# A change to a kernel

A Trainium2 kernel in Tile for eight cores. Each change is traced through the code before it is run; then its result is given, and at the end why.

## The inputs

From the reference program:

~~~python
D_MODEL = 1024
BATCH = 1
SEQ = 2048
DEPTH = 1
GRID_W = 64
CTX_LEN = 256
HEAD_DIM = 64
D_MIX = D_MODEL
A_WIDTH = D_MIX // 4
B_WIDTH = 3 * D_MIX // 8
C_WIDTH = D_MIX - A_WIDTH - B_WIDTH
A_BLOCKS = A_WIDTH // HEAD_DIM
B_HEADS = B_WIDTH // HEAD_DIM
C_HEADS = C_WIDTH // HEAD_DIM
CONV_W = 4
CONV_PAD_LEFT = 2
LRU_C = 8.0
GLA_RANK = 16
GLA_TAU = 16.0
CHUNK = 64
D_FF = 4 * D_MODEL
POS_BASE = 10000.0
EPS = 1e-6
SPLIT_SIZES = [A_WIDTH] * 2 + [B_WIDTH] * 4 + [GLA_RANK] + [C_WIDTH] * 4 + [C_HEADS] * 4
D_IN = sum(SPLIT_SIZES)
kernel_name = "hybrid_rglru_gla_mlstm_dit"
_drawn_inputs = setup_float32
def setup_float32(seed: int = 0) -> dict:
    key = jax.random.key(0)
    ks = jax.random.split(key, 24)
    def nrm(k, shape, s):
        return s * jax.random.normal(k, shape, jnp.float32)
    x = nrm(ks[0], (BATCH, SEQ, D_MODEL), 1.0)
    c = nrm(ks[1], (BATCH, D_MODEL), 1.0)
    ctx = nrm(ks[2], (BATCH, CTX_LEN, D_MODEL), 1.0)
    c_ctx = nrm(ks[3], (D_MODEL,), 1.0)
    ada_w = nrm(ks[4], (DEPTH, D_MODEL, 6 * D_MODEL), D_MODEL ** -0.5)
    ada_b = nrm(ks[5], (DEPTH, 6 * D_MODEL), 0.01)
    norm1_g = 1.0 + nrm(ks[6], (DEPTH, D_MODEL), 0.02)
    norm2_g = 1.0 + nrm(ks[7], (DEPTH, D_MODEL), 0.02)
    w_in = nrm(ks[8], (DEPTH, D_MODEL, D_IN), D_MODEL ** -0.5)
    conv_w = nrm(ks[9], (DEPTH, CONV_W, A_WIDTH), CONV_W ** -0.5)
    conv_b = nrm(ks[10], (DEPTH, A_WIDTH), 0.01)
    lru_gate_w = nrm(ks[11], (DEPTH, 2, 2, A_BLOCKS, HEAD_DIM, HEAD_DIM), HEAD_DIM ** -0.5)
    lru_gate_b = nrm(ks[12], (DEPTH, 2, 2, A_WIDTH), 0.01)
    p = jax.random.uniform(ks[13], (DEPTH, 2, A_WIDTH), jnp.float32, 0.9, 0.999)
    lru_lambda = jnp.log(p) - jnp.log1p(-p)
    gla_w2 = nrm(ks[14], (DEPTH, 2, GLA_RANK, B_WIDTH), GLA_RANK ** -0.5)
    gla_b2 = 2.0 + nrm(ks[15], (DEPTH, 2, B_WIDTH), 0.1)
    i_bias = nrm(ks[16], (DEPTH, 2, C_HEADS), 0.1)
    f_bias = jnp.linspace(3.0, 6.0, C_HEADS, dtype=jnp.float32) + nrm(ks[17], (DEPTH, 2, C_HEADS), 0.1)
    mlstm_gate_b = jnp.stack([i_bias, f_bias], axis=2)
    head_norm_g = 1.0 + nrm(ks[18], (DEPTH, D_MIX), 0.02)
    w_out = nrm(ks[19], (DEPTH, D_MIX, D_MODEL), D_MIX ** -0.5)
    mlp_w1 = nrm(ks[20], (DEPTH, D_MODEL, D_FF), D_MODEL ** -0.5)
    mlp_w2 = nrm(ks[21], (DEPTH, D_FF, D_MODEL), D_FF ** -0.5)
    final_g = 1.0 + nrm(ks[22], (D_MODEL,), 0.02)
    return {"x": x, "c": c, "ctx": ctx, "c_ctx": c_ctx, "ada_w": ada_w, "ada_b": ada_b,
            "norm1_g": norm1_g, "norm2_g": norm2_g, "w_in": w_in, "conv_w": conv_w, "conv_b": conv_b,
            "lru_gate_w": lru_gate_w, "lru_gate_b": lru_gate_b, "lru_lambda": lru_lambda,
            "gla_w2": gla_w2, "gla_b2": gla_b2, "mlstm_gate_b": mlstm_gate_b, "head_norm_g": head_norm_g,
            "w_out": w_out, "mlp_w1": mlp_w1, "mlp_w2": mlp_w2, "final_g": final_g}
def setup_float32(seed=0):
    import zlib
    import numpy as np
    out = dict(_drawn_inputs(seed))
    spreads = {}
    factors = {'ada_b': 2.709,
     'norm1_g': 3.212,
     'norm2_g': 11.104,
     'conv_b': 8.0,
     'lru_gate_b': 51.105,
     'head_norm_g': 22.028,
     'final_g': 8.161}
    for name, (base, spread) in spreads.items():
        noise = np.random.default_rng([zlib.crc32(name.encode()), seed]).standard_normal(out[name].shape)
        drawn = base * np.exp(spread * noise) if base else spread * noise
        out[name] = __import__('jax').numpy.asarray(drawn.astype(out[name].dtype))
    for name, factor in factors.items():
        out[name] = (out[name] * factor).astype(out[name].dtype)
    return out
def setup_inputs():
    return {k: jnp.asarray(v).astype(jnp.bfloat16) for k, v in setup_float32(0).items()}
~~~

## The kernel

This version passes the check below. Parts that the changes do not touch are left out, as marked.

~~~python
import math
import numpy as np
import ml_dtypes
import concourse.bass as bass
from concourse import mybir
from concourse.replica_groups import get_cc_xor_peer_info
BF = mybir.dt.bfloat16
F32 = mybir.dt.float32
AF = mybir.ActivationFunctionType
ALU = mybir.AluOpType
AX = mybir.AxisListType
GROUPS = [list(range(8))]
NPBF = ml_dtypes.bfloat16
NT = 294
L0 = 2
C0 = 261
LR = 290
EPS = 1e-6
def input_shard_spec():
    s = ("core_a", "core_b", "hbm")
    return {"ada_w": (None, None, s), "ada_b": (None, s)}
def _consts():
# ... lines 23 to 32 left out
    def tab(idx):
        a = (np.float32(idx) * freqs).astype(np.float32)
        return np.concatenate([np.sin(a), np.cos(a)]).astype(np.float32)
    def hl(v):
        hi = v.astype(NPBF).astype(np.float32)
        return hi, v - hi
# ... lines 39 to 93 left out
def kernel(tc, ins, outs):
    nc = tc.nc
    V, A, T, G = nc.vector, nc.scalar, nc.tensor, nc.gpsimd
    out = outs[0]
    cbn, co, cfn, fo, rtn, pcn = _consts()
    cb_d = [nc.inline_tensor(x, name="cst_bf%d" % i) for i, x in enumerate(cbn)]
# ... lines 100 to 102 left out
    pid = nc.sync.partition_id()
    def dma(o, i):
        nc.sync.dma_start(out=o, in_=i)
    def dmaa(o, i):
        nc.scalar.dma_start(out=o, in_=i)
    def tt(o, a, b, op, e=V):
        e.tensor_tensor(out=o, in0=a, in1=b, op=op)
    def ts(o, a, s1, s2, op0, op1=None, e=V):
        if op1 is None:
            e.tensor_scalar(out=o, in0=a, scalar1=s1, scalar2=None, op0=op0)
        else:
            e.tensor_scalar(out=o, in0=a, scalar1=s1, scalar2=s2, op0=op0, op1=op1)
    def stt(o, a, s, b, op0, op1):
        V.scalar_tensor_tensor(out=o, in0=a, scalar=s, in1=b, op0=op0, op1=op1)
    tanhs = []
    NOSYNC = mybir.DependencyInfo(mybir.DependencyClass.NoSync, mybir.DependencyReason.DATA)
    def act(o, i, f, bias=0.0, scale=1.0, accum=None):
        kw = {} if accum is None else dict(accum_out=accum)
        x = A.activation(o, i, f, bias=bias, scale=scale, **kw)
        if f == AF.Tanh:
            tanhs.append(x)
    def mm(o, l, r, st, sp):
        T.matmul(o, lhsT=l, rhs=r, start=st, stop=sp)
    with tc.sbuf_pool(name="w", bufs=1) as W, tc.sbuf_pool(name="s", bufs=1) as P, \
            tc.psum_pool(name="ps", bufs=4) as PS, \
            tc.psum_pool(name="pp", bufs=4) as PJ:
        def ps(shape, dt=F32):
            return PS.tile(shape, dt, name="ps", tag="ps")
        def pj(shape, dt=F32):
            return PJ.tile(shape, dt, name="pj", tag="pj")
        def table(i):
            return A.add_instruction(mybir.InstLoadActFuncSet(
                act_func_set_id=i, name=nc.get_next_instruction_name(), engine=mybir.EngineType.Activation))
        table(6)
        vecs = P.tile([32, 128], BF, name="vecs")
        vecs2 = P.tile([64, 128], BF, name="vecs2")
        V.memset(vecs[:], 0.0)
        V.memset(vecs2[:], 0.0)
        VR = {}
        vn = [0, 0]
        def vec(key, ap, n, g=1):
            VR[key] = (g, vn[g])
            dma((vecs, vecs2)[g][vn[g]:vn[g] + n, :], ap)
            vn[g] += n
        cbt = [P.tile([128, x.shape[1]], BF, name="cb%d" % i) for i, x in enumerate(cbn)]
        def C(k, rows=128):
            g, o, n = co[k]
            return cbt[g][0:rows, o:o + n]
        def wt(i, shape, nm):
            return W.tile(shape, BF, name=nm, tag="a%d" % i)
        vec("c", ins["c"][0].rearrange("(j p) -> j p", p=128), 8, 0)
        vec("cc", ins["c_ctx"].rearrange("(j p) -> j p", p=128), 8, 0)
        vec("adab", ins["ada_b"][0].rearrange("(j p) -> j p", p=128), 6, 0)
        dma(cbt[0][:], cb_d[0][:, :])
        rt = P.tile([12, 512], BF, name="rt", tag="lf")
        dma(rt[:], rt_d[bass.ds(pid, 1), :, :].squeeze(0))
        dma(cbt[1][:], cb_d[1][:, :])
        xb = wt(4, [128, 2, 1024], "xb")
        x3b = wt(5, [38, 1024], "x3b")
        dma(x3b[2:34, :], ins["ctx"][0, bass.ds(pid * 32, 32), :])
        dma(x3b[0:2, :], ins["ctx"][0, bass.ds((pid * 32 + 254) % 256, 2), :])
        dma(x3b[34:35, :], ins["ctx"][0, bass.ds((pid * 32 + 32) % 256, 1), :])
        dma(x3b[35:37, :], ins["x"][0, bass.ds((pid * 256 + 2046) % 2048, 2), :])
        dma(x3b[37:38, :], ins["x"][0, bass.ds((pid * 256 + 256) % 2048, 1), :])
        for t in range(2):
            dma(xb[:, t, :], ins["x"][0, bass.ds(pid * 256 + t * 128, 128), :])
        adaw = [wt(6, [128, 8, 384], "adaw0"), wt(7, [128, 8, 384], "adaw1")]
        ada_src = ins["ada_w"][0].rearrange("(j p) n -> p j n", p=128)
# ... lines 171 to 174 left out
        wsm = W.tile([128, 8, 40], BF, name="wsm")
        dma(wsm[:, :, 0:16], win[:, :, 2048:2064])
        dma(wsm[:, :, 16:40], win[:, :, 3600:3624])
        w2p = P.tile([32, 2, 384], BF, name="w2p", tag="w2p")
# ... lines 179 to 181 left out
        gbb = P.tile([128, 1], BF, name="gbb")
# ... lines 183 to 193 left out
        pc = P.tile([128, 40], F32, name="pc")
        cf = P.tile([128, cfn.shape[1]], F32, name="cf")
        def CF(k):
            o, n = fo[k]
            return cf[:, o:o + n]
        mine = P.tile([128, 6, 2], F32, name="mine")
        gbias = P.tile([128, 1], F32, name="gbias")
        onecol = P.tile([128, 1], F32, name="onecol")
        V.memset(onecol[:], 1.0)
        epsc = P.tile([128, 1], F32, name="epsc")
        V.memset(epsc[:], EPS)
        tiny = P.tile([128, 1], F32, name="tiny")
        V.memset(tiny[:], 1e-30)
        def rstd_of(ss, n, shape):
            r = P.tile(shape, F32, name="rstd", tag="rstd%d" % shape[1], bufs=2)
            act(r[:], ss, AF.Ln, bias=epsc[0:shape[0]], scale=1.0 / n)
            act(r[:], r[:], AF.Exp, scale=-0.5)
            return r
        vf = P.tile([128, 96], F32, name="vf")
        def vecT(g):
            vv, n = (vecs, vecs2)[g], (32, 64)[g]
            pv = ps([128, 128], BF)
            T.transpose(pv[:, 0:n], vv[:], C("ident")[0:n, 0:n])
            V.tensor_copy(vf[:, 32 * g:32 * g + n], pv[:, 0:n])
        vecT(0)
        def VF(k, n):
            g, o = VR[k]
            return vf[:, 32 * g + o:32 * g + o + n]
        cact = P.tile([128, 2, 8], BF, name="cact")
        ce = P.tile([128, 16], F32, name="ce")
# ... lines 224 to 227 left out
        hT = P.tile([128, 8, NT], BF, name="hT", tag="hT")
        x32 = P.tile([128, 2, 1024], F32, name="x32")
        pts, xfs, xns = {}, {}, {}
        for t in (2, 0, 1):
            n = 38 if t == 2 else 128
            src = x3b[:] if t == 2 else xb[:, t, :]
            if t == 2:
                x3f = P.tile([38, 1024], F32, name="x3f", tag="q1")
# ... lines 236 to 252 left out
        for t in (2, 0, 1):
            n = 38 if t == 2 else 128
            xf = xfs[t]
            ss = P.tile([128, 1], F32, name="ss", tag="ss", bufs=2)
            junk = P.tile([128, 1024], BF, name="junk", tag="junk")
            act(junk[0:n, :], xf, AF.Square, accum=ss[0:n])
            r = rstd_of(ss[0:n], 1024, [n, 1])
            xn = P.tile([128, 1024], BF, name="xn", tag="t2k", bufs=3)
# ... lines 261 to 269 left out
        mods = P.tile([128, 8, 12], F32, name="mods")
        with tc.collective(replica_groups=GROUPS, shared_outs=[mods[:]], sems=1) as cc:
            (r,) = cc.sems
            inc = cc.remote_dma_broadcast_einops(
                mods[:], mine[:].rearrange("p a b -> p (a b)"), remote_sem=r, repeat="R p f -> S p R f")
            cc.wait_inc(r, inc, acquire=[mods[:]])
        for x in (cf, cbt[2], pc):
            V.tensor_copy(x[0:1, 0:1], mine[0:1, 0, 0:1])
# ... lines 278 to 280 left out
        selp = P.tile([128, 12, 64], BF, name="selp")
        G.tensor_copy(selp[:], C("oh").unsqueeze(2).to_broadcast([128, 12, 64]))
        selpf = P.tile([128, 12, 64], F32, name="selpf", tag="Y")
# ... lines 284 to 294 left out
        wg = P.tile([128, 8, 128], BF, name="wg")
        V.memset(wg[:], 0.0)
        lgw = ins["lru_gate_w"][0].rearrange("d g (t hh) i e -> hh i (d g t) e", hh=2)
        for hh in range(2):
# ... lines 299 to 303 left out
        def mod(m, v):
            return modv[:, m * 8:(m + 1) * 8, v]
        vecT(1)
        s1 = P.tile([128, 2, 8], F32, name="s1")
        h1 = P.tile([128, 2, 8], F32, name="h1")
# ... lines 309 to 311 left out
        s2 = P.tile([128, 8], F32, name="s2")
        stt(s2[:], mod(4, 0), 1.0, VF("n2", 8), ALU.add, ALU.mult)
        for t in (2, 0, 1):
            pt = pts[t]
            if t == 2:
                def bc(x, m):
                    return x.unsqueeze(2).to_broadcast([128, 8, m])
                for (o, a, m, v) in ((259, 0, 35, 1), (0, 35, 2, 0), (258, 37, 1, 0)):
                    tmp = P.tile([128, 8, 35], F32, name="htmp", tag="htmp", bufs=1)
# ... lines 321 to 329 left out
        def bcast_mods():
            gsrc = P.tile([128, 16], BF, name="gsrc")
            for i, m in enumerate((2, 5)):
                V.tensor_copy(gsrc[:, 8 * i:8 * i + 8], mod(m, 0))
            pg = ps([16, 128], BF)
            T.transpose(pg[:], gsrc[:], C("ident"))
            grow = P.tile([16, 128], BF, name="grow")
            V.tensor_copy(grow[:], pg[:])
            res = []
            for i, tag in enumerate(("tr", "g2b")):
                gb = P.tile([128, 1024], BF, name="gb%d" % i, tag=tag)
                for hf in range(2):
                    pg = ps([128, 512])
                    for j4 in range(4):
                        j = i * 8 + hf * 4 + j4
                        mm(pg[:, j4 * 128:(j4 + 1) * 128], C("ident")[0:16, j:j + 1].to_broadcast([16, 128]), grow[:], True, True)
                    A.copy(gb[:, hf * 512:(hf + 1) * 512], pg[:])
                res.append(gb)
            return res
        sp = P.tile([128, 4], F32, name="sp")
        spt = P.tile([128, 4], F32, name="spt")
        act(spt[:], VF("lam", 4), AF.Abs)
        act(spt[:], spt[:], AF.Exp, scale=-1.0)
        act(spt[:], spt[:], AF.Ln, bias=onecol[:])
        stt(sp[:], VF("lam", 4), 0.0, spt[:], ALU.min, ALU.subtract)
        ts(sp[:], sp[:], -4.0, None, ALU.mult)
        nsp = P.tile([128, 4], F32, name="nsp")
        ts(nsp[:], sp[:], -1.0, None, ALU.mult)
        dgc = P.tile([128, 8, 128], BF, name="dgc", tag="t2k", bufs=3)
        for j in range(8):
            ts(dgc[:, j, :], C("ident"), VF("cw", 8)[:, j:j + 1], None, ALU.mult)
        V.tensor_copy(gbias[:], gbb[:])
        ts(gbias[0:32, :], CF("ident")[0:32, 22:23], gbias[0:32, :], None, ALU.add)
        wm = P.tile([128, 8, 128], BF, name="wm", tag="qi")
        V.memset(wm[:], 0.0)
        for (o, a, n) in ((6, 0, 16), (64, 16, 6), (96, 22, 6), (0, 28, 6), (32, 34, 6)):
            V.tensor_copy(wm[:, :, o:o + n], wsm[:, :, a:a + n])
        NF = 291
        def projT(w, a, c0=L0, n=NF):
            p = pj([128, 512])
            for k in range(8):
                mm(p[:, 0:n], w[:, k, a:a + 128], hT[:, k, c0:c0 + n], k == 0, k == 7)
            return p
        CT = C0 - L0
        pmisc = projT(wm, 0)
        mrow = P.tile([128, 288], F32, name="mrow")
        act(mrow[:, 0:256], pmisc[:, 0:256], AF.Identity, bias=gbias[:])
        act(mrow[:, 256:288], pmisc[:, CT:CT + 32], AF.Identity, bias=gbias[:])
        lrb = P.tile([32, 288], BF, name="lrb")
        V.tensor_copy(lrb[:], mrow[0:32, :])
        msg2 = P.tile([128, 36], F32, name="msg2")
        R = 38
        lf = P.tile([R, 288], F32, name="lf", tag="lf")
        lt = P.tile([R, 288], F32, name="lt", tag="lt")
# ... lines 384 to 387 left out
        Fc = P.tile([R, 288], F32, name="Fc")
# ... lines 389 to 392 left out
        gs = P.tile([R, 288], F32, name="gs")
        tt(gs[:], mrow[64:64 + R, :], Fc[:], ALU.subtract)
        gmx = P.tile([R, 2], F32, name="gmx")
        V.reduce_max(gmx[:, 0:1], gs[:, 0:256], axis=AX.X)
        V.reduce_max(gmx[:, 1:2], gs[:, 256:288], axis=AX.X)
        st = P.tile([R, 4], F32, name="st")
# ... lines 399 to 409 left out
        ngm = P.tile([R, 2], F32, name="ngm")
        ts(ngm[:], gmx[:], -1.0, None, ALU.mult)
        ee = P.tile([R, 288], BF, name="ee")
# ... lines 413 to 418 left out
        eeT = P.tile([128, 3, R], BF, name="eeT")
# ... lines 420 to 424 left out
        gT = P.tile([128, 2, R], F32, name="gT")
        V.tensor_copy(gT[:], pg[:, :, 0:R])
        mid = P.tile([128, 6, 2], F32, name="mid")
        strt = P.tile([128, 6], F32, name="strt")
        endd = P.tile([128, 6], F32, name="endd")
        cend = P.tile([128, 6], F32, name="cend")
        cst = P.tile([128, 6], F32, name="cst")
        cend16 = P.tile([128, 6], F32, name="cend16")
        eq = P.tile([128, 6, 256], BF, name="eq", tag="eq")
        ek = P.tile([128, 6, 256], BF, name="ek", tag="ek")
        ekc = P.tile([128, 6, 32], BF, name="ekc")
        for d in range(2):
            la = P.tile([128, 3, LR], F32, name="la", tag="la")
            Pc = P.tile([128, 3, LR], F32, name="Pc", tag="Pc")
            az = P.tile([128, 3, LR], F32, name="az", tag="az")
# ... lines 440 to 464 left out
            rel = P.tile([128, 3, 256], F32, name="rel", tag="az")
# ... lines 466 to 476 left out
        fe = P.tile([128, 3, 6, 2], F32, name="fe")
# ... lines 478 to 483 left out
        ev2 = P.tile([128, 8, 36], F32, name="ev2")
        with tc.collective(replica_groups=GROUPS, shared_outs=[ev2[:]], sems=1) as cc:
            (r,) = cc.sems
            inc = cc.remote_dma_broadcast_einops(ev2[:], msg2[:], remote_sem=r, repeat="R p f -> S p R f")
            cc.wait_inc(r, inc, acquire=[ev2[:]])
        xab = P.tile([128, 2, NT], BF, name="xab")
        for t in range(2):
# ... lines 491 to 494 left out
        xc = P.tile([128, 2, NF], BF, name="xc")
# ... lines 496 to 500 left out
        kbT = P.tile([128, 3, NF], BF, name="kbT", tag="kbT")
        kcT = P.tile([128, 3, NF], BF, name="kcT", tag="kcT")
        vb = P.tile([128, 3, 384], BF, name="vb", tag="vb")
        vc = P.tile([128, 3, 6, 65], BF, name="vc", tag="vc")
# ... lines 505 to 522 left out
        ve = P.tile([128, 3, 2, 6, 65], BF, name="ve", tag="ve")
# ... lines 524 to 527 left out
        ktok = P.tile([128, 3, 3, 128], BF, name="ktok", tag="ktok")
# ... lines 529 to 534 left out
        MC = 204
        msg3 = P.tile([128, 8, MC], BF, name="msg3", tag="m3")
# ... lines 537 to 541 left out
        def msgv(off):
            return msg3[:, :, off:off + 48].rearrange("p s (t c) -> p t s c", c=8)
        def mview(pt):
            return pt[:, :, 0:64].rearrange("p t (s c) -> p t s c", c=8)
        def m4(off, src):
            V.tensor_copy(msgv(off), mview(src))
# ... lines 548 to 556 left out
        kd = P.tile([128, 6, 288], BF, name="kd", tag="kd")
# ... lines 558 to 560 left out
        kdt = P.tile([128, 3, 6, 128], BF, name="kdt", tag="q2")
# ... lines 562 to 576 left out
        ut = P.tile([128, 2, 6, 64], F32, name="ut", tag="q1")
# ... lines 578 to 581 left out
        ux = P.tile([128, 6, 128], BF, name="ux")
        V.memset(ux[:], 0.0)
        for d in range(2):
            for hh in range(2):
                b = slice(64 * hh, 64 * hh + 64)
                tt(ux[b, d * 3:d * 3 + 3, 64 * hh:64 * hh + 64], pu[d][b, d * 3:d * 3 + 3, :],
                   fe[b, 2, d * 3:d * 3 + 3, 0:1].to_broadcast([64, 3, 64]), ALU.mult)
        rc3 = P.tile([128, 8, MC], BF, name="rc3", tag="rc3")
        with tc.collective(replica_groups=GROUPS, shared_outs=[rc3[:]], sems=1) as cc:
            (r,) = cc.sems
            inc = cc.remote_dma_broadcast_einops(rc3[:], msg3[:], remote_sem=r, rearrange="R p S f -> S p R f")
            cc.wait_inc(r, inc, acquire=[rc3[:]])
        qbT = P.tile([128, 3, 256], BF, name="qbT", tag="qbT")
        qcT = P.tile([128, 3, 256], BF, name="qcT")
        for (w, dst) in ((wl["qb"], qbT), (wl["qc"], qcT)):
            for p in range(3):
                pq = projT(w, p * 128, L0, 256)
                act(dst[:, p, :], pq[:, 0:256], AF.Copy, scale=0.125)
        Fs = P.tile([128, 12, 17], F32, name="Fs", tag="Fs")
        ms = P.tile([128, 6, 17], F32, name="ms")
# ... lines 602 to 604 left out
        evm = ev2[:, :, 0:24].rearrange("p r (t f) -> p f t r", f=4)
        def order(x, d):
            return x if d == 0 else x[:, :, ::-1]
        for d in range(2):
# ... lines 609 to 613 left out
        ma = P.tile([128, 6, 17], F32, name="ma")
        fl = "p a b -> p (a b)"
        V.tensor_tensor_scan(ma[:].rearrange(fl), Fs[:, 6:12, :].rearrange(fl), ms[:].rearrange(fl), 0.0, ALU.add, ALU.max)
        AA = P.tile([128, 12, 17], F32, name="AA")
        BB = P.tile([128, 6, 17], F32, name="BB")
# ... lines 619 to 626 left out
        for m in range(2):
            x_ = P.tile([128, 6, 8, 17], F32, name="AXf%d" % m, tag=("az", "ax1")[m])
# ... lines 629 to 631 left out
        def own(dst, src, n, nm):
            t_ = P.tile([128, 2 * n, 17], F32, name="own_" + nm)
            tt(t_[:].rearrange("p (d n) s -> p d n s", d=2), src.rearrange("p (d n) s -> p d n s", d=2),
               ohm.unsqueeze(2).to_broadcast([128, 2, n, 17]), ALU.mult)
            V.reduce_sum(dst, t_[:], axis=AX.X)
        mo = P.tile([128, 6], F32, name="mo")
# ... lines 638 to 642 left out
        mor = P.tile([R, 1], F32, name="mor")
        V.tensor_copy(mor[:], pmr[:])
        U8 = []
        for m in range(2):
            x_ = P.tile([128, 6, 8, 17], F32, name="U8%d" % m, tag=("la", "Pc")[m])
            V.memset(x_[:, :, :, 0:1], 0.0)
            U8.append(x_)
        for d in range(2):
            for (stp, off) in ((1, 96), (9, 0)):
                for m in range(2):
# ... lines 653 to 658 left out
                    else:
                        b = BB[:, 3 * d:3 * d + 3, stp:stp + 8]
                        if d:
                            b = b[:, :, ::-1]
                        tt(o, s, b.unsqueeze(2).to_broadcast([128, 3, 8, 8]), ALU.mult)
        fl3 = "p a b c -> p (a b c)"
        So = P.tile([128, 12, 8, 17], BF, name="So", tag="m3")
# ... lines 666 to 668 left out
        msg4 = P.tile([128, 8, 96], BF, name="msg4", tag="w2p")
        for m in range(2):
            for d in range(2):
                o = msg4[:, :, 48 * m + 24 * d:48 * m + 24 * d + 24].rearrange("p r (t c) -> p t c r", c=8)
                s = So[:, 6 * m + 3 * d:6 * m + 3 * d + 3, :, 8:16]
                if d:
# ... lines 675 to 679 left out
        rc4 = P.tile([128, 8, 96], BF, name="rc4", tag="kbT")
        with tc.collective(replica_groups=GROUPS, shared_outs=[rc4[:]], sems=1) as cc:
            (r,) = cc.sems
            inc = cc.remote_dma_broadcast_einops(rc4[:], msg4[:], remote_sem=r, rearrange="R p S f -> S p R f")
            cc.wait_inc(r, inc, acquire=[rc4[:]])
        with tc.issue_after(lastu.ins), tc.issue_after(lastscan.ins):
            with tc.issue_after(lastln.ins):
                hb = P.tile([128, 8], F32, name="hb")
                ts(hb[:], VF("lgb", 8), 0.5, None, ALU.mult)
                tr = P.tile([128, 4, NF], BF, name="tr", tag="tr")
                ti = P.tile([128, 4, NF], BF, name="ti", tag="ti")
                rs = P.tile([128, 2, 4], F32, name="rs")
                aa = P.tile([128, 4, NF], F32, name="aa", tag="aa")
                tu = P.tile([128, 4, NF], BF, name="tu", tag="tu")
                V.memset(tr[:], 0.0)
                for d in range(2):
                    for t in range(2):
                        i = d * 2 + t
                        pr = ps([128, 512])
                        mm(pr[:, 0:NF], wg[:, d * 4 + t, :], xc[:, t, :], True, True)
                        act(tr[:, i, 0:256], pr[:, 0:256], AF.Tanh, bias=hb[:, d * 4 + t:d * 4 + t + 1], scale=0.5, accum=rs[:, 0, i:i + 1])
                        act(tr[:, i, CT:CT + 32], pr[:, CT:CT + 32], AF.Tanh, bias=hb[:, d * 4 + t:d * 4 + t + 1], scale=0.5, accum=rs[:, 1, i:i + 1])
                        pi = ps([128, 512])
                        mm(pi[:, 0:NF], wg[:, d * 4 + 2 + t, :], xc[:, t, :], True, True)
                        act(ti[:, i, :], pi[:, 0:NF], AF.Tanh, bias=hb[:, d * 4 + 2 + t:d * 4 + 3 + t], scale=0.5)
                        act(tu[:, i, :], tr[:, i, :], AF.Tanh, bias=sp[:, i:i + 1], scale=sp[:, i:i + 1])
                        act(aa[:, i, :], tr[:, i, :], AF.Exp, bias=nsp[:, i:i + 1], scale=nsp[:, i:i + 1])
            Mx = P.tile([R, 256], F32, name="Mx", tag="lf")
# ... lines 708 to 710 left out
            M2 = P.tile([102, 256], BF, name="M2")
            V.memset(M2[:], 0.0)
            ts(M2[0:R, :], Mx[:], -1.0, None, ALU.mult)
            stt(M2[64:64 + R, :], Mx[:], -1.0, M2[0:R, :], ALU.mult, ALU.subtract)
            em = P.tile([R, 256], F32, name="em", tag="lt")
            tt(em[:], Mx[:], Fc[:, 0:256], ALU.add)
# ... lines 717 to 720 left out
            emT = P.tile([128, 2, R], F32, name="emT")
            V.tensor_copy(emT[:], pem[:, :, 0:R])
            qd = P.tile([128, 6, 256], BF, name="qd")
            qi = P.tile([128, 6, 256], BF, name="qi", tag="qi")
# ... lines 725 to 730 left out
            stm = P.tile([128, 6, 4, 128], BF, name="stm", tag="q2")
            for h in range(6):
# ... lines 733 to 735 left out
                for d in range(2):
                    for c in range(2):
                        sl = slice(c * 128, (c + 1) * 128)
                        mm(pss[:, d * 2 + c, :], kd[b, d * 3 + p, sl], qd[b, d * 3 + p, sl], True, True)
                tt(stm[:, h].rearrange("p a b -> p (a b)"), pss[:].rearrange("p a b -> p (a b)"), C("mask4"), ALU.mult)
            with tc.issue_after(lastln.ins):
                gT2 = P.tile([128, 8, 256], BF, name="gT2", tag="q1")
                hg = VF("hg", 8)
                hgh = P.tile([128, 8], F32, name="hgh")
                ts(hgh[:], hg, 0.5, None, ALU.mult)
                for j in range(8):
                    w, a = ((wl["ga"], j), (wl["gb"], j - 2), (wl["oc"], j - 5))[0 if j < 2 else 1 if j < 5 else 2]
                    pg = projT(w, a * 128, L0, 256)
                    th = P.tile([128, 256], F32, name="th", tag="tm", bufs=3)
                    if j < 2:
                        xg = P.tile([128, 256], F32, name="xg", tag="tm", bufs=3)
                        act(xg[:], pg[:, 0:256], AF.Copy)
                        x2 = P.tile([128, 256], F32, name="x2g", tag="tm", bufs=3)
# ... lines 754 to 769 left out
            qin = P.tile([128, 6, 256], BF, name="qin", tag="eq")
            eb = P.tile([128, 6, 256], BF, name="eb", tag="ek")
# ... lines 772 to 777 left out
            for h in range(6):
# ... lines 779 to 784 left out
                for d in range(2):
# ... lines 786 to 790 left out
                    for q in range(3):
                        isd = q in dg
                        mm(pd[:, q, :], sel, M2[:, ln[q] * 128:(ln[q] + 1) * 128], True, not isd)
                        if isd:
                            mm(pd[:, q, :], C("ident"), mneg[:, d * 128:(d + 1) * 128], False, True)
                    dd = P.tile([128, 3, 128], BF, name="dd", tag="dd", bufs=3)
                    k1 = 2 if d == 0 else 1
                    row = 32 * d + h
                    act(dd[:, 0:k1, :], pd[:, 0:k1, :], AF.Exp, bias=gT[:, 0, row:row + 1])
                    act(dd[:, k1:3, :], pd[:, k1:3, :], AF.Exp, bias=gT[:, 1, row:row + 1])
                    tt(wml[d][:, h].rearrange("p a b -> p (a b)"), pq[:, d:d + 3, :].rearrange("p a b -> p (a b)"),
                       dd[:].rearrange("p a b -> p (a b)"), ALU.mult)
            bx = P.tile([128, 4, NF], BF, name="bx", tag="bx")
            act(bx[:], aa[:], AF.Square)
            stt(tu[:], bx[:], 1.0, tu[:], ALU.add, ALU.mult)
        L6 = table(6)
        for x in tanhs:
            tc.add_manual_dep(L6.ins, x.ins.name, NOSYNC, reason="table order")
        after = tc.issue_after(L6.ins)
        after.__enter__()
        act(tu[:], tu[:], AF.Ln, bias=tiny[:], scale=0.25)
        act(tu[:], tu[:], AF.Exp, scale=0.5)
        for d in range(2):
            stt(bx[:, 2 * d:2 * d + 2, :], ti[:, 2 * d:2 * d + 2, :], 1.0, xc[:], ALU.add, ALU.mult)
        tt(bx[:], bx[:], tu[:], ALU.mult)
        hl = P.tile([128, 4, 288], BF, name="hl", tag="tr")
        for i in range(4):
            for (o, a, n) in ((0, 0, 256), (256, CT, 32)):
                ov, av, bv = hl[:, i, o:o + n], aa[:, i, a:a + n], bx[:, i, a:a + n]
                if i >= 2:
                    ov, av, bv = ov[:, ::-1], av[:, ::-1], bv[:, ::-1]
                V.tensor_tensor_scan(ov, av, bv, 0.0, ALU.mult, ALU.add)
        lru = P.tile([128, 16], F32, name="lru")
        ts(rs[:, 0, :], rs[:, 0, :], 256.0, None, ALU.add)
        ts(rs[:, 1, :], rs[:, 1, :], 32.0, None, ALU.add)
        tt(rs[:], rs[:], nsp[:].unsqueeze(1).to_broadcast([128, 2, 4]), ALU.mult)
        act(lru[:, 0:8], rs[:].rearrange("p a b -> p (a b)"), AF.Exp)
        V.tensor_copy(lru[:, 8:10], hl[:, 0:2, 255])
        V.tensor_copy(lru[:, 10:12], hl[:, 2:4, 0])
        V.tensor_copy(lru[:, 12:14], hl[:, 0:2, 287])
        V.tensor_copy(lru[:, 14:16], hl[:, 2:4, 256])
        evl = P.tile([128, 8, 16], F32, name="evl")
        with tc.collective(replica_groups=GROUPS, shared_outs=[evl[:]], sems=1) as cc:
            (r,) = cc.sems
            inc = cc.remote_dma_broadcast_einops(evl[:], lru[:], remote_sem=r, repeat="R p f -> S p R f")
            cc.wait_inc(r, inc, acquire=[evl[:]])
        nus = P.tile([128, 6, 17], F32, name="nus")
        V.memset(nus[:, :, 0:1], 0.0)
        las = P.tile([128, 2, 4, 17], F32, name="las")
        V.memset(las[:, :, :, 0:1], 0.0)
        for d in range(2):
            for (stp, x) in ((1, 1), (9, 0)):
                s = rc3[:, :, 192 + 6 * x + 3 * d:192 + 6 * x + 3 * d + 3].rearrange("p r t -> p t r")
                b = order(BB[:, 3 * d:3 * d + 3, stp:stp + 8], d)
                tt(order(nus[:, 3 * d:3 * d + 3, stp:stp + 8], d), s, b, ALU.mult)
                for q in range(2):
                    s = evl[:, :, 8 * q + 4 * x + 2 * d:8 * q + 4 * x + 2 * d + 2].rearrange("p r t -> p t r")
                    V.tensor_copy(order(las[:, q, 2 * d:2 * d + 2, stp:stp + 8], d), s)
        no = P.tile([128, 6, 17], F32, name="no")
        V.tensor_tensor_scan(no[:].rearrange(fl), AA[:, 6:12, :].rearrange(fl), nus[:].rearrange(fl), 0.0, ALU.mult, ALU.add)
        lo = P.tile([128, 4, 17], F32, name="lo")
        V.tensor_tensor_scan(lo[:].rearrange(fl), las[:, 0].rearrange(fl), las[:, 1].rearrange(fl), 0.0, ALU.mult, ALU.add)
        nprev = P.tile([128, 6], F32, name="nprev")
        own(nprev[:], no[:], 3, "n")
        h0 = P.tile([128, 4], F32, name="h0")
        own(h0[:], lo[:], 2, "h")
        hh_ = P.tile([128, 4, 256], BF, name="hh", tag="tu")
        for i in range(4):
            ov, av, bv = hh_[:, i, :], aa[:, i, 0:256], bx[:, i, 0:256]
            if i >= 2:
                ov, av, bv = ov[:, ::-1], av[:, ::-1], bv[:, ::-1]
            V.tensor_tensor_scan(ov, av, bv, h0[:, i:i + 1], ALU.mult, ALU.add)
        ya = P.tile([128, 2, 256], BF, name="ya", tag="ti")
        tt(ya[:], hh_[:, 0:2, :], hh_[:, 2:4, :], ALU.add)
        Sb = P.tile([128, 6, 128], BF, name="Sb", tag="kcT")
        Cb = P.tile([128, 6, 130], BF, name="Cb", tag="qbT")
        V.memset(Sb[:], 0.0)
        V.memset(Cb[:], 0.0)
        for hh in range(2):
            b = slice(64 * hh, 64 * hh + 64)
            s = rc4[b, :, 0:48].rearrange("p r (t c) -> p t r c", c=8)
            act(Sb[b, :, 64 * hh:64 * hh + 64].rearrange("p t (r c) -> p t r c", c=8), s, AF.Copy)
            s = rc4[b, :, 48:96].rearrange("p r (t c) -> p t r c", c=8)
            V.tensor_copy(Cb[b, :, 65 * hh:65 * hh + 64].rearrange("p t (r c) -> p t r c", c=8), s)
            V.tensor_copy(Cb[b, :, 65 * hh + 64], nprev[b, :])
        wos = ins["w_out"][0].rearrange("(j p) n -> p j n", p=128)
        wout = []
        for i in range(3):
            n = min(3, 8 - 3 * i)
            w = wt((0, 1, 8)[i], [128, n, 1024], "wo%d" % i)
            dma(w[:], wos[:, 3 * i:3 * i + n, :])
            wout.append(w)
        h2T = P.tile([128, 8, 256], BF, name="h2T", tag="hT")
        g1b, g2b = bcast_mods()
        yns = []
        for c in range(2):
# ... lines 887 to 912 left out
            den = P.tile([128, 2, 6], F32, name="den", tag="den", bufs=2)
            den2 = P.tile([128, 2, 6], F32, name="den2", tag="den2", bufs=2)
# ... lines 915 to 921 left out
            yc = P.tile([128, 2, 6, 64], F32, name="yc", tag=("ve", "kd")[c])
            for d in range(2):
                tt(yc[:, d], pCv[d][:, :, 0:64], den[:, d, :].unsqueeze(2).to_broadcast([128, 6, 64]), ALU.mult)
            Y = P.tile([128, 1024], F32, name="Y", tag=("Y", "aa")[c])
# ... lines 926 to 931 left out
            sq = P.tile([128, 1024], BF, name="sq", tag="junk")
            act(sq[:], Y[:], AF.Square)
            s16 = P.tile([128, 16], F32, name="s16", tag="s16", bufs=2)
            V.reduce_sum(s16[:], sq[:].rearrange("p (h e) -> p h e", e=64), axis=AX.X)
            r16 = rstd_of(s16[:], 64, [128, 16])
            yn = P.tile([128, 16, 64], BF, name="yn", tag=("la", "Pc")[c])
            tt(yn[:], Y[:].rearrange("p (h e) -> p h e", e=64), r16[:].unsqueeze(2).to_broadcast([128, 16, 64]), ALU.mult)
            yns.append(yn)
        for c in range(2):
# ... lines 941 to 946 left out
            yT = P.tile([128, 8, 128], BF, name="yT", tag="t2k", bufs=3)
            tt(yT[:], pt[:], gT2[:, :, sl], ALU.mult)
            xx = x32[:, c, :]
            for hf in range(2):
# ... lines 951 to 954 left out
                tm = P.tile([128, 512], F32, name="tm", tag="tm", bufs=3)
                tt(tm[:], po[:], g1b[:, nsl], ALU.mult)
                tt(xx[:, nsl], xx[:, nsl], tm[:], ALU.add)
        for c in range(2):
            sl = slice(c * 128, (c + 1) * 128)
            xx = x32[:, c, :]
            ss = P.tile([128, 1], F32, name="ss", tag="ss", bufs=2)
            junk = P.tile([128, 1024], BF, name="junk", tag="junk")
            act(junk[:], xx, AF.Square, accum=ss[:])
            r = rstd_of(ss[:], 1024, [128, 1])
            xn = P.tile([128, 1024], BF, name="xn", tag="t2k", bufs=3)
# ... lines 966 to 975 left out
        fg = P.tile([128, 1024], BF, name="fg", tag="ktok")
        dma(fg[:], ins["final_g"].rearrange("(o n) -> o n", o=1).to_broadcast([128, 1024]))
        uT = [P.tile([128, 8, 256], BF, name="uT%d" % i, tag=("q1", "q2", "aa", "ve")[i]) for i in range(4)]
# ... lines 979 to 989 left out
        for i in range(11):
# ... lines 991 to 993 left out
            else:
                w = P.tile([128, n, 1024], BF, name="w2_%d" % i, tag="Y")
            dma(w[:], w2s[:, 3 * i:3 * i + n, :])
            w2t.append(w)
        LAG = 4
        for i in range(11 + LAG):
            for c, p in ((0, i), (1, i - LAG)):
                if not 0 <= p < 11:
                    continue
                for f in range(3 * p, min(3 * p + 3, 32)):
# ... lines 1004 to 1006 left out
                    ur = P.tile([128, 128], BF, name="ur", tag="ur", bufs=3)
# ... lines 1008 to 1010 left out
        og = [[P.tile([128, 1024], BF, name="og%d%d" % (c, q), tag=ogt[7 * c + q]) for q in range(7)] for c in range(2)]
# ... lines 1012 to 1015 left out
        with tc.collective(replica_groups=GROUPS, shared_outs=[x[:] for y in og for x in y], sems=3) as cc:
            for c in range(2):
                xx = x32[:, c, :]
                s2h = P.tile([128, 2], F32, name="s2h", tag="s2h", bufs=2)
                for hf in range(2):
# ... lines 1021 to 1024 left out
                    tm = P.tile([128, 512], F32, name="tm", tag="tm", bufs=3)
                    tt(tm[:], pacc[:], g2b[:, nsl], ALU.mult)
                    tt(xx[:, nsl], xx[:, nsl], tm[:], ALU.add)
                    junk = P.tile([128, 512], BF, name="junk", tag="junk")
                    act(junk[:], xx[:, nsl], AF.Square, accum=s2h[:, hf:hf + 1])
                xg0 = P.tile([128, 512], F32, name="xg0", tag="tm", bufs=3)
# ... lines 1031 to 1033 left out
                yo = P.tile([128, 1024], BF, name="yo", tag="t2k", bufs=3)
                act(yo[:, 0:512], xg0[:], AF.Copy, scale=r[:])
                stt(yo[:, 512:1024], xx[:, 512:1024], r[:], fg[:, 512:1024], ALU.mult, ALU.mult)
                for pi, (a, b) in enumerate((((0, 1024),), ((0, 512), (512, 1024)))[c]):
                    sem = cc.sems[c + pi]
                    for arm in tc.SwitchCoreId([mybir.EngineType.Pool]):
# ... lines 1040 to 1045 left out
                        else:
                            cc.wait_entry_barrier(synchronizes=[])
                            n = 0
                            for q in range(1, 8):
                                n += get_cc_xor_peer_info(core + q, q, node_id_4=arm.node_id_4).peer_dma_mask.bit_count()
                            cc.wait_inc(sem, n, acquire=[x[:, a:b] for x in og[c]])
                    dma(out[0, c * 128:(c + 1) * 128, a:b], yo[:, a:b])
                    for q in range(7):
# ... lines 1054 to 1056 left out
~~~

## The check

Each version is built for the chip and then run in the instruction-level simulator with its race detector on. The run must end, and the outputs must be finite and agree with the reference within bounds. A version can fail by a data race, a semaphore race, a deadlock, NaN or inf, wrong values, a read of memory that it has not written, or a refusal by the build. The simulator fills memory that was never written with NaN and refuses most reads of bytes that still belong to an earlier tile. Tile gives a tile its slot at its first write; tiles of one tag take their slots in the order in which the code first writes them, while other ready work may be reordered; a deadlock over slots is found when the kernel is built.

## Change 1, to the kernel above

~~~diff
--- before.py
+++ after.py
@@ -144,7 +144,7 @@
             VR[key] = (g, vn[g])
             dma((vecs, vecs2)[g][vn[g]:vn[g] + n, :], ap)
             vn[g] += n
-        cbt = [P.tile([128, x.shape[1]], BF, name="cb%d" % i) for i, x in enumerate(cbn)]
+        cbt = [P.tile([128, 1024 if i == 1 else x.shape[1]], BF, name="cb%d" % i) for i, x in enumerate(cbn)]
         def C(k, rows=128):
             g, o, n = co[k]
             return cbt[g][0:rows, o:o + n]
@@ -156,7 +156,7 @@
         dma(cbt[0][:], cb_d[0][:, :])
         rt = P.tile([12, 512], BF, name="rt", tag="lf")
         dma(rt[:], rt_d[bass.ds(pid, 1), :, :].squeeze(0))
-        dma(cbt[1][:], cb_d[1][:, :])
+        dma(cbt[1][:, 0:cbn[1].shape[1]], cb_d[1][:, :])
         xb = wt(4, [128, 2, 1024], "xb")
         x3b = wt(5, [38, 1024], "x3b")
         dma(x3b[2:34, :], ins["ctx"][0, bass.ds(pid * 32, 32), :])
@@ -336,7 +336,7 @@
             grow = P.tile([16, 128], BF, name="grow")
             V.tensor_copy(grow[:], pg[:])
             res = []
-            for i, tag in enumerate(("tr", "g2b")):
+            for i, tag in enumerate(("tr", "cb1")):
                 gb = P.tile([128, 1024], BF, name="gb%d" % i, tag=tag)
                 for hf in range(2):
                     pg = ps([128, 512])
@@ -358,6 +358,20 @@
         dgc = P.tile([128, 8, 128], BF, name="dgc", tag="t2k", bufs=3)
         for j in range(8):
             ts(dgc[:, j, :], C("ident"), VF("cw", 8)[:, j:j + 1], None, ALU.mult)
+        NP = 292
+        tr = P.tile([128, 4, NP], BF, name="tr", tag="tr")
+        aa = P.tile([128, 4, NP], F32, name="aa", tag="aa")
+        tu = P.tile([128, 4, NP], BF, name="tu", tag="tu")
+        bx = P.tile([128, 4, NP], BF, name="bx", tag="bx")
+        for (x, v) in ((tr, 0.0), (aa, 0.0), (bx, 0.0)):
+            G.memset(x[:, :, 256:259], v)
+            G.memset(x[:, :, 291:292], v)
+        Cb = P.tile([128, 6, 130], BF, name="Cb")
+        G.memset(Cb[:], 0.0)
+        hb = P.tile([128, 8], F32, name="hb")
+        ts(hb[:], VF("lgb", 8), 0.5, None, ALU.mult)
+        hgh = P.tile([128, 8], F32, name="hgh")
+        ts(hgh[:], VF("hg", 8), 0.5, None, ALU.mult)
         V.tensor_copy(gbias[:], gbb[:])
         ts(gbias[0:32, :], CF("ident")[0:32, 22:23], gbias[0:32, :], None, ALU.add)
         wm = P.tile([128, 8, 128], BF, name="wm", tag="qi")
@@ -591,6 +605,48 @@
             (r,) = cc.sems
             inc = cc.remote_dma_broadcast_einops(rc3[:], msg3[:], remote_sem=r, rearrange="R p S f -> S p R f")
             cc.wait_inc(r, inc, acquire=[rc3[:]])
+        Sb = P.tile([128, 6, 128], BF, name="Sb", tag="ktok")
+        G.memset(Sb[:], 0.0)
+        rs = P.tile([128, 2, 4], F32, name="rs")
+        lru = P.tile([128, 16], F32, name="lru")
+        hl = P.tile([128, 4, NP], BF, name="hl", tag="tr")
+        ti = P.tile([128, 4, NP], BF, name="ti", tag="ti")
+        with tc.issue_after(lastln.ins):
+            for d in range(2):
+                for t in range(2):
+                    i = d * 2 + t
+                    pr = ps([128, 512])
+                    mm(pr[:, 0:NF], wg[:, d * 4 + t, :], xc[:, t, :], True, True)
+                    act(tr[:, i, 0:256], pr[:, 0:256], AF.Tanh, bias=hb[:, d * 4 + t:d * 4 + t + 1], scale=0.5, accum=rs[:, 0, i:i + 1])
+                    act(tr[:, i, CT:CT + 32], pr[:, CT:CT + 32], AF.Tanh, bias=hb[:, d * 4 + t:d * 4 + t + 1], scale=0.5, accum=rs[:, 1, i:i + 1])
+                    pi = ps([128, 512])
+                    mm(pi[:, 0:NF], wg[:, d * 4 + 2 + t, :], xc[:, t, :], True, True)
+                    act(ti[:, i, 0:NF], pi[:, 0:NF], AF.Tanh, bias=hb[:, d * 4 + 2 + t:d * 4 + 3 + t], scale=0.5)
+                    act(tu[:, i, :], tr[:, i, :], AF.Tanh, bias=sp[:, i:i + 1], scale=sp[:, i:i + 1])
+                    for (a, b) in ((0, 256), (CT, CT + 32)):
+                        act(aa[:, i, a:b], tr[:, i, a:b], AF.Exp, bias=nsp[:, i:i + 1], scale=nsp[:, i:i + 1])
+            a2_ = P.tile([128, 4, NP], BF, name="asq", tag="tr")
+            act(a2_[:], aa[:], AF.Square)
+            stt(tu[:], a2_[:], 1.0, tu[:], ALU.add, ALU.mult)
+            lrus = []
+            lrus.append(A.activation(tu[:], tu[:], AF.Sqrt, scale=0.25))
+            for d in range(2):
+                stt(ti[:, 2 * d:2 * d + 2, 0:NF], ti[:, 2 * d:2 * d + 2, 0:NF], 1.0, xc[:], ALU.add, ALU.mult)
+            for (a, b) in ((0, 256), (CT, NF)):
+                tt(bx[:, :, a:b], ti[:, :, a:b], tu[:, :, a:b], ALU.mult)
+            for d in range(2):
+                o, a, b = (x[:, 2 * d:2 * d + 2, :].rearrange("p a b -> p (a b)") for x in (hl, aa, bx))
+                if d:
+                    o, a, b = o[:, ::-1], a[:, ::-1], b[:, ::-1]
+                V.tensor_tensor_scan(o, a, b, 0.0, ALU.mult, ALU.add)
+            ts(rs[:, 0, :], rs[:, 0, :], 256.0, None, ALU.add)
+            ts(rs[:, 1, :], rs[:, 1, :], 32.0, None, ALU.add)
+            tt(rs[:], rs[:], nsp[:].unsqueeze(1).to_broadcast([128, 2, 4]), ALU.mult)
+            act(lru[:, 0:8], rs[:].rearrange("p a b -> p (a b)"), AF.Exp)
+            V.tensor_copy(lru[:, 8:10], hl[:, 0:2, 255])
+            V.tensor_copy(lru[:, 10:12], hl[:, 2:4, 0])
+            V.tensor_copy(lru[:, 12:14], hl[:, 0:2, 290])
+            V.tensor_copy(lru[:, 14:16], hl[:, 2:4, 259])
         qbT = P.tile([128, 3, 256], BF, name="qbT", tag="qbT")
         qcT = P.tile([128, 3, 256], BF, name="qcT")
         for (w, dst) in ((wl["qb"], qbT), (wl["qc"], qcT)):
@@ -666,7 +722,9 @@
         for m in range(2):
             sl = slice(6 * m, 6 * m + 6)
             lastscan = V.tensor_tensor_scan(So[:, sl].rearrange(fl3), AXf[m][:].rearrange(fl3), U8[m][:].rearrange(fl3), 0.0, ALU.mult, ALU.add)
-        msg4 = P.tile([128, 8, 96], BF, name="msg4", tag="w2p")
+        msg4 = P.tile([128, 8, 128], BF, name="msg4", tag="w2p")
+        V.tensor_copy(msg4[:, :, 96:112], lru[:].unsqueeze(1).to_broadcast([128, 8, 16]))
+        tt(msg4[:, :, 112:128], lru[:].unsqueeze(1).to_broadcast([128, 8, 16]), msg4[:, :, 96:112], ALU.subtract)
         for m in range(2):
             for d in range(2):
                 o = msg4[:, :, 48 * m + 24 * d:48 * m + 24 * d + 24].rearrange("p r (t c) -> p t c r", c=8)
@@ -677,33 +735,12 @@
                     act(o, s, AF.Copy)
                 else:
                     V.tensor_copy(o, s)
-        rc4 = P.tile([128, 8, 96], BF, name="rc4", tag="kbT")
+        rc4 = P.tile([128, 8, 128], BF, name="rc4", tag="kbT")
         with tc.collective(replica_groups=GROUPS, shared_outs=[rc4[:]], sems=1) as cc:
             (r,) = cc.sems
             inc = cc.remote_dma_broadcast_einops(rc4[:], msg4[:], remote_sem=r, rearrange="R p S f -> S p R f")
             cc.wait_inc(r, inc, acquire=[rc4[:]])
         with tc.issue_after(lastu.ins), tc.issue_after(lastscan.ins):
-            with tc.issue_after(lastln.ins):
-                hb = P.tile([128, 8], F32, name="hb")
-                ts(hb[:], VF("lgb", 8), 0.5, None, ALU.mult)
-                tr = P.tile([128, 4, NF], BF, name="tr", tag="tr")
-                ti = P.tile([128, 4, NF], BF, name="ti", tag="ti")
-                rs = P.tile([128, 2, 4], F32, name="rs")
-                aa = P.tile([128, 4, NF], F32, name="aa", tag="aa")
-                tu = P.tile([128, 4, NF], BF, name="tu", tag="tu")
-                V.memset(tr[:], 0.0)
-                for d in range(2):
-                    for t in range(2):
-                        i = d * 2 + t
-                        pr = ps([128, 512])
-                        mm(pr[:, 0:NF], wg[:, d * 4 + t, :], xc[:, t, :], True, True)
-                        act(tr[:, i, 0:256], pr[:, 0:256], AF.Tanh, bias=hb[:, d * 4 + t:d * 4 + t + 1], scale=0.5, accum=rs[:, 0, i:i + 1])
-                        act(tr[:, i, CT:CT + 32], pr[:, CT:CT + 32], AF.Tanh, bias=hb[:, d * 4 + t:d * 4 + t + 1], scale=0.5, accum=rs[:, 1, i:i + 1])
-                        pi = ps([128, 512])
-                        mm(pi[:, 0:NF], wg[:, d * 4 + 2 + t, :], xc[:, t, :], True, True)
-                        act(ti[:, i, :], pi[:, 0:NF], AF.Tanh, bias=hb[:, d * 4 + 2 + t:d * 4 + 3 + t], scale=0.5)
-                        act(tu[:, i, :], tr[:, i, :], AF.Tanh, bias=sp[:, i:i + 1], scale=sp[:, i:i + 1])
-                        act(aa[:, i, :], tr[:, i, :], AF.Exp, bias=nsp[:, i:i + 1], scale=nsp[:, i:i + 1])
             Mx = P.tile([R, 256], F32, name="Mx", tag="lf")
             V.memset(Mx[:], 0.0)
             V.tensor_tensor_scan(Mx[0:6, :], gs[0:6, 0:256], gs[0:6, 0:256], mor[0:6], ALU.max, ALU.max)
@@ -741,8 +778,6 @@
             with tc.issue_after(lastln.ins):
                 gT2 = P.tile([128, 8, 256], BF, name="gT2", tag="q1")
                 hg = VF("hg", 8)
-                hgh = P.tile([128, 8], F32, name="hgh")
-                ts(hgh[:], hg, 0.5, None, ALU.mult)
                 for j in range(8):
                     w, a = ((wl["ga"], j), (wl["gb"], j - 2), (wl["oc"], j - 5))[0 if j < 2 else 1 if j < 5 else 2]
                     pg = projT(w, a * 128, L0, 256)
@@ -800,40 +835,8 @@
                     act(dd[:, k1:3, :], pd[:, k1:3, :], AF.Exp, bias=gT[:, 1, row:row + 1])
                     tt(wml[d][:, h].rearrange("p a b -> p (a b)"), pq[:, d:d + 3, :].rearrange("p a b -> p (a b)"),
                        dd[:].rearrange("p a b -> p (a b)"), ALU.mult)
-            bx = P.tile([128, 4, NF], BF, name="bx", tag="bx")
-            act(bx[:], aa[:], AF.Square)
-            stt(tu[:], bx[:], 1.0, tu[:], ALU.add, ALU.mult)
-        L6 = table(6)
-        for x in tanhs:
-            tc.add_manual_dep(L6.ins, x.ins.name, NOSYNC, reason="table order")
-        after = tc.issue_after(L6.ins)
-        after.__enter__()
-        act(tu[:], tu[:], AF.Ln, bias=tiny[:], scale=0.25)
-        act(tu[:], tu[:], AF.Exp, scale=0.5)
-        for d in range(2):
-            stt(bx[:, 2 * d:2 * d + 2, :], ti[:, 2 * d:2 * d + 2, :], 1.0, xc[:], ALU.add, ALU.mult)
-        tt(bx[:], bx[:], tu[:], ALU.mult)
-        hl = P.tile([128, 4, 288], BF, name="hl", tag="tr")
-        for i in range(4):
-            for (o, a, n) in ((0, 0, 256), (256, CT, 32)):
-                ov, av, bv = hl[:, i, o:o + n], aa[:, i, a:a + n], bx[:, i, a:a + n]
-                if i >= 2:
-                    ov, av, bv = ov[:, ::-1], av[:, ::-1], bv[:, ::-1]
-                V.tensor_tensor_scan(ov, av, bv, 0.0, ALU.mult, ALU.add)
-        lru = P.tile([128, 16], F32, name="lru")
-        ts(rs[:, 0, :], rs[:, 0, :], 256.0, None, ALU.add)
-        ts(rs[:, 1, :], rs[:, 1, :], 32.0, None, ALU.add)
-        tt(rs[:], rs[:], nsp[:].unsqueeze(1).to_broadcast([128, 2, 4]), ALU.mult)
-        act(lru[:, 0:8], rs[:].rearrange("p a b -> p (a b)"), AF.Exp)
-        V.tensor_copy(lru[:, 8:10], hl[:, 0:2, 255])
-        V.tensor_copy(lru[:, 10:12], hl[:, 2:4, 0])
-        V.tensor_copy(lru[:, 12:14], hl[:, 0:2, 287])
-        V.tensor_copy(lru[:, 14:16], hl[:, 2:4, 256])
-        evl = P.tile([128, 8, 16], F32, name="evl")
-        with tc.collective(replica_groups=GROUPS, shared_outs=[evl[:]], sems=1) as cc:
-            (r,) = cc.sems
-            inc = cc.remote_dma_broadcast_einops(evl[:], lru[:], remote_sem=r, repeat="R p f -> S p R f")
-            cc.wait_inc(r, inc, acquire=[evl[:]])
+        evl = P.tile([128, 8, 16], F32, name="evl", tag="htmp")
+        tt(evl[:], rc4[:, :, 96:112], rc4[:, :, 112:128], ALU.add)
         nus = P.tile([128, 6, 17], F32, name="nus")
         V.memset(nus[:, :, 0:1], 0.0)
         las = P.tile([128, 2, 4, 17], F32, name="las")
@@ -854,18 +857,16 @@
         own(nprev[:], no[:], 3, "n")
         h0 = P.tile([128, 4], F32, name="h0")
         own(h0[:], lo[:], 2, "h")
-        hh_ = P.tile([128, 4, 256], BF, name="hh", tag="tu")
-        for i in range(4):
-            ov, av, bv = hh_[:, i, :], aa[:, i, 0:256], bx[:, i, 0:256]
-            if i >= 2:
-                ov, av, bv = ov[:, ::-1], av[:, ::-1], bv[:, ::-1]
-            V.tensor_tensor_scan(ov, av, bv, h0[:, i:i + 1], ALU.mult, ALU.add)
+        hh_ = P.tile([128, 4, NP], BF, name="hh", tag="tu")
+        V.tensor_copy(bx[:, 0, 291:292], h0[:, 1:2])
+        V.tensor_copy(bx[:, 2:4, 256], h0[:, 2:4])
+        for d in range(2):
+            o, a, b = (x[:, 2 * d:2 * d + 2, :].rearrange(fl) for x in (hh_, aa, bx))
+            if d:
+                o, a, b = o[:, ::-1], a[:, ::-1], b[:, ::-1]
+            V.tensor_tensor_scan(o, a, b, 0.0 if d else h0[:, 0:1], ALU.mult, ALU.add)
         ya = P.tile([128, 2, 256], BF, name="ya", tag="ti")
-        tt(ya[:], hh_[:, 0:2, :], hh_[:, 2:4, :], ALU.add)
-        Sb = P.tile([128, 6, 128], BF, name="Sb", tag="kcT")
-        Cb = P.tile([128, 6, 130], BF, name="Cb", tag="qbT")
-        V.memset(Sb[:], 0.0)
-        V.memset(Cb[:], 0.0)
+        tt(ya[:], hh_[:, 0:2, 0:256], hh_[:, 2:4, 0:256], ALU.add)
         for hh in range(2):
             b = slice(64 * hh, 64 * hh + 64)
             s = rc4[b, :, 0:48].rearrange("p r (t c) -> p t r c", c=8)
@@ -873,6 +874,11 @@
             s = rc4[b, :, 48:96].rearrange("p r (t c) -> p t r c", c=8)
             V.tensor_copy(Cb[b, :, 65 * hh:65 * hh + 64].rearrange("p t (r c) -> p t r c", c=8), s)
             V.tensor_copy(Cb[b, :, 65 * hh + 64], nprev[b, :])
+        L6 = table(6)
+        for x in tanhs + lrus:
+            tc.add_manual_dep(L6.ins, x.ins.name, NOSYNC, reason="table order")
+        after = tc.issue_after(L6.ins)
+        after.__enter__()
         wos = ins["w_out"][0].rearrange("(j p) n -> p j n", p=128)
         wout = []
         for i in range(3):
~~~

### Trace

1. The hunks, in order.
- `cbt[1]` widens to 1024 columns; its DMA fills `0:cbn[1].shape[1]`.
- `gb1` moves from tag "g2b" to "cb1".
- `tr`, `aa`, `tu`, `bx` are created early with NP = 292. GpSimd zeroes columns 256:259 and 291:292 of `tr`, `aa`, `bx`. `Cb` gets its own slot and an early memset; `hb`, `hgh` move up.
- After the rc3 collective: `Sb` in tag "ktok", and the whole local LRU block with `asq` and `hl` in tag "tr", a Sqrt replacing Ln/Exp, and two joined scans instead of eight.
- `msg4` and `rc4` grow to 128 columns and carry `lru` as two bf16 parts.
- The old gate block, local scans and evl collective go; `evl` becomes a sum in tag "htmp".
- The final scans are joined, using `h0` in `bx` separators.
- `L6` moves after the `Cb` copies and also depends on `lrus`.

2. Is every column written before it is read? CT = 261 - 2 = 259, so CT+32 = 291 = NF. `tr` gets 0:256 and 259:291 from Tanh, 256:259 and 291:292 from `G.memset`: all 292. `aa` gets the same ranges from Exp and memset. `tu[:, i, :]` reads all of `tr`. `asq` reads all of `aa`. `bx` gets 0:256 and 259:291 from the multiply, the rest from memset. `ti` is written 0:291 and read only 0:256, 259:291 and 0:NF. Column 291 of `ti` is never read. Closed.

3. Do the names share slot "tr" safely? `hl` is created before `asq`, but the slot goes at first write. First writes: `tr` (memset), `asq` (Square), `hl` (scan), later `gb0`. The last read of `tr` is the Exp into `aa`, which Square needs anyway. The last read of `asq` is the `stt` into `tu`, upstream of the scan. `hl` is last read by the four copies into `lru`. There is no cycle.

4. Local scan, d=0: 584 flattened columns. 0..255 scan with start 0; 256..258 have a=0, b=0, state 0; 259..290 are context; 291 gives 0; tile 1 starts clean at flattened 292. d=1 reversed: column 291 of tile 3 gives 0, 290 down to 259 context, 258..256 reset, 255..0, then 291 of tile 2 resets. The finals are 255 and 290 forward, 0 and 259 backward, which the copies read. The old 287 and 256 were the same positions in the 288-wide packing (256+31, 256+0). Closed.

5. Final scan: the start is `h0[:, 0:1]` for tile 0. At tile 0 column 291, a=0 and b=`h0[:, 1:2]`, so tile 1 starts from h0[1]. Backward, tile 3 column 256 holds h0[3] and a=0, so 255 starts from it; tile 2 column 256 holds h0[2]. The junk at 257..290 is wiped by that zero. Carrying h0 in bf16 costs one rounding of about 2^-9, comparable to bf16 `hh_`. `ya` reads 0:256 only. The writes into `bx` follow the local scans' reads of the same tile, a tracked dependency.

6. Can Sqrt see a negative number? sp = -4·(min(lam,0) - ln(1+e^-|lam|)) is positive. The Tanh argument is sp·tr + sp with tr ≥ -1, so it is at least 0; gates saturated at tr = -1 give exactly 0. (a²+1)·tanh is then at least 0, and equals 1 - a² by the identity tanh(x)(1+e^-2x). Sqrt(0.25·that) has the 0.5 that Exp(0.5·Ln) had; at 0 it gives 0 instead of about 1e-15. The Trainium skill's ScalarE page says a missing function yields wrong values, yet also that a back-end pass puts a load before every activation needing one. `L6` is made to follow Sqrt and all Tanh instructions, and everything traced on ACT afterwards follows `L6`. Exp after Sqrt for `lru[:, 0:8]` relies on that same pass. Closed on that statement.

7. The message: `msg4[:, :, 96:112]` is bf16(lru), and 112:128 is lru minus that. Both are the same for all eight destinations, so "R p S f -> S p R f" places source R's values in `rc4[:, R, 96:128]`. `evl` = hi + lo in fp32, about 16 bits, with [p, source, 16] as before. All of msg4 is written before sending: 0:96 by the existing copies. The removed collective takes its own `wait_inc` and semaphore with it; `evl` is covered by the rc4 `acquire`. `evl` needs 512 bytes in "htmp" (1120), whose tiles are dead by then.

8. Is `Sb` in "ktok" too early? `ktok` (2304 bytes) holds `Sb` (1536). `Sb` follows `ktok` and precedes `fg`. The printed lines after `Sb` do not read `ktok`; its consumers and the tags of `wml` are partly left out. The GpSimd memset precedes the ACT writes by tile dependency. `Cb` moves out of "qbT" into its own slot; its memset precedes the V copies likewise.

9. `gb1` in "cb1": all reads of group-1 constants must precede its first write. `bcast_mods` reads "ident", as does `vecT(0)` at the start, which points to group 0; the grouping is in `_consts`, left out. The printed lines cannot show a late group-1 reader, nor whether its width is at most 1024.

10. Early slots: between the early memsets and the LRU block no printed tile takes "tr", "aa", "tu" or "bx". After it, "tu" goes to `hh_`, "ti" to `ya`, and "aa" to Y of c=1, once `hh_` has read `aa`. `hb` and `hgh` follow `vecT(1)`. `lastln` must exist by the new block; its definition is left out, though the printed Ln work for `sp` lies earlier. The PSUM tiles `pr` and `pi` have readers directly behind them, and `pu` is consumed by `ux` before. No cycle.

11. Space: minus 2048 (g2b) and 512 (evl), plus 1560 (Cb), 512 (msg4), 302 (rc4), small padding, and 2048 less twice the old cb1 width. The net is small or negative for a wide cb1; the total cannot be formed.

12. Engine rules: GpSimd touches only SBUF; the scans take flat SBUF views, the forward final one with an fp32 [128,1] initial; the mixed-dtype subtract is an ordinary SBUF operation. Nothing illegal is found.

13. Weighing: no printed line fails. The riskiest new access is the joined scan across separators, closed by the memsets `G.memset(x[:, :, 256:259], v)` and `G.memset(x[:, :, 291:292], v)`. What remains are the left-out readers of "cb1" and "ktok", which could give a slot deadlock. The forecast is a pass.

Verdict before the run: it passes the check (chance of passing: 80 in 100).

### Result

The version passed the check.

## Why change 1 passed

A near version produced NaN or inf:

~~~text
concourse.bass_interp.WorkerFailure: Worker process crashed during simulation: 1 (exit code 1), 3 (exit code 1), 7 (exit code 1)
Worker 1 raised bass_rust.NonfiniteError: msg4_1089 has 4 nan elements, 0.0244140625%
(The other workers' errors are in this exception's `raised`, and on stderr.)
~~~

From that version to this one:

~~~diff
--- before.py
+++ after.py
@@ -724,5 +724,6 @@
             lastscan = V.tensor_tensor_scan(So[:, sl].rearrange(fl3), AXf[m][:].rearrange(fl3), U8[m][:].rearrange(fl3), 0.0, ALU.mult, ALU.add)
         msg4 = P.tile([128, 8, 128], BF, name="msg4", tag="w2p")
-        V.tensor_copy(msg4[:, :, 96:128].bitcast(F32), lru[:].unsqueeze(1).to_broadcast([128, 8, 16]))
+        V.tensor_copy(msg4[:, :, 96:112], lru[:].unsqueeze(1).to_broadcast([128, 8, 16]))
+        tt(msg4[:, :, 112:128], lru[:].unsqueeze(1).to_broadcast([128, 8, 16]), msg4[:, :, 96:112], ALU.subtract)
         for m in range(2):
             for d in range(2):
@@ -835,5 +836,6 @@
                     tt(wml[d][:, h].rearrange("p a b -> p (a b)"), pq[:, d:d + 3, :].rearrange("p a b -> p (a b)"),
                        dd[:].rearrange("p a b -> p (a b)"), ALU.mult)
-        evl = rc4[:, :, 96:128].bitcast(F32)
+        evl = P.tile([128, 8, 16], F32, name="evl", tag="htmp")
+        tt(evl[:], rc4[:, :, 96:112], rc4[:, :, 112:128], ALU.add)
         nus = P.tile([128, 6, 17], F32, name="nus")
         V.memset(nus[:, :, 0:1], 0.0)
~~~

The closest place to break was the `lru` payload inside the bf16 tile `msg4`. The near version stored it with `msg4[:, :, 96:128].bitcast(F32)`, so each fp32 number occupied two bf16 columns. One of those columns holds the low 16 mantissa bits. They are arbitrary in `lru[:, 0:8]`, which Exp writes, and zero in `lru[:, 8:16]`, which is copied from the bf16 tile `hl`. Where the bits in the bf16 exponent position are all ones and those in the bf16 mantissa position are not all zero, a bf16 reader sees NaN although the fp32 number is finite.

The message names `msg4_1089` with 4 NaN elements at 0.0244140625%. That is 4 of 16384, or 128 x 128, which is likely one destination's slice of the tile. Evenly spread bits would make about 4 of the 1024 low halves that come from `lru[:, 0:8]` NaN, so 4 is the expected size.

The passing version writes ordinary bf16 numbers: `msg4[:, :, 96:112]` holds the rounded value, `msg4[:, :, 112:128]` the remainder. `tt(evl[:], rc4[:, :, 96:112], rc4[:, :, 112:128], ALU.add)` rebuilds about 16 significant bits in fp32. The deciding rule fits the message: a payload is tested for finiteness in the dtype in which it is read, here bf16 for `msg4[:]`. Whether the bitcast form gives right results on a chip is not run.

The joined scans hold because zeroed `aa` separators reset the state between rows.

The trace in hindsight. Step 7 decided the transport: it found 96:112 to be bf16(lru), 112:128 the remainder, and `evl` their fp32 sum. It did not say why two numeric parts are needed where raw fp32 bits fail, so the finiteness risk was closed without being named. Steps 2, 4 and 5 soundly closed the separators and the joined scans; the positions 255, 290, 0 and 259 recount correctly.

Step 9 rested on the left-out `_consts`, step 8 on left-out readers of `ktok`, and step 10 on the unprinted definition of `lastln`. Step 11 formed no total. The pass settles for the build that "cb1" and "ktok" cause no slot deadlock and that the space suffices. It also settles that values remain within bounds with Sqrt and a bf16 `h0`.

To carry over. When fp32 data joins a bf16 message, check whether its bits are reinterpreted or its values converted. A bitcast low half can read as NaN in a check that reads it as bf16, while a rounded part plus a remainder stays finite for finite values within range.
